# A change to a kernel

A Trainium2 kernel in raw Bass. Each change is traced through the code before it is run; then its result is given, and at the end why.

## The inputs

From the reference program:

~~~python
D_MODEL = 1024
BATCH = 1
SEQ = 1024
DEPTH = 1
DEC_BATCH = 1
DEC_SEQ = 64
PAST_LEN = 1024
CHUNK = 64
Q_BLOCK = 128
MIX_WIDTH = D_MODEL // 2
H_A = 4
DV_A = MIX_WIDTH // H_A
DK_A = DV_A // 2
QK_A = H_A * DK_A
GATE_RANK = 16
GATE_TAU = 16.0
H_B = 8
DH_B = MIX_WIDTH // H_B
N_BRANCH = 2
N_GROUPS = 4
EXPERTS_PER_GROUP = 8
N_EXPERTS = N_GROUPS * EXPERTS_PER_GROUP
TOP_K = 2
D_EXPERT = D_MODEL // 2
MOE_BLOCK = 128
RMS_EPS = 1e-6
SPLIT_POINTS = (QK_A, 2 * QK_A, 2 * QK_A + MIX_WIDTH, 2 * QK_A + 2 * MIX_WIDTH,
                2 * QK_A + 2 * MIX_WIDTH + GATE_RANK, 2 * QK_A + 3 * MIX_WIDTH + GATE_RANK,
                2 * QK_A + 4 * MIX_WIDTH + GATE_RANK, 2 * QK_A + 5 * MIX_WIDTH + GATE_RANK)
IN_WIDTH = 2 * QK_A + 5 * MIX_WIDTH + GATE_RANK + N_BRANCH * D_MODEL
kernel_name = 'gla_stickbreak_hmoe_stream_step'
_drawn_inputs = setup_inputs
def setup_inputs(seed: int = 0) -> dict:
    key = jax.random.key(seed)
    ks = jax.random.split(key, 24)
    f32 = jnp.float32
    def nrm(k, shape, scale):
        return jax.random.normal(k, shape, f32) * scale
    return {
        'x_prompt': nrm(ks[0], (BATCH, SEQ, D_MODEL), 1.0),
        'x_sample': nrm(ks[1], (DEC_BATCH, DEC_SEQ, D_MODEL), 1.0),
        'state_gla': nrm(ks[2], (DEPTH, DEC_BATCH, H_A, DK_A, DV_A), 0.5),
        'cache_sb_k': nrm(ks[3], (DEPTH, DEC_BATCH, PAST_LEN, H_B, DH_B), 1.0),
        'cache_sb_v': nrm(ks[4], (DEPTH, DEC_BATCH, PAST_LEN, H_B, DH_B), 1.0),
        'norm_mix_gain': 1.0 + nrm(ks[5], (DEPTH, D_MODEL), 0.02),
        'w_in': nrm(ks[6], (DEPTH, D_MODEL, IN_WIDTH), D_MODEL ** -0.5),
        'w_gla_gate_up': nrm(ks[7], (DEPTH, GATE_RANK, QK_A), GATE_RANK ** -0.5),
        'b_gla_gate': nrm(ks[8], (DEPTH, QK_A), 0.02),
        'gla_norm_gain': 1.0 + nrm(ks[9], (DEPTH, DV_A), 0.02),
        'w_branch': nrm(ks[10], (DEPTH, N_BRANCH, MIX_WIDTH, D_MODEL), MIX_WIDTH ** -0.5),
        'w_out': nrm(ks[11], (DEPTH, D_MODEL, D_MODEL), D_MODEL ** -0.5),
        'norm_ffn_gain': 1.0 + nrm(ks[12], (DEPTH, D_MODEL), 0.02),
        'w_router_group': nrm(ks[13], (DEPTH, D_MODEL, N_GROUPS), D_MODEL ** -0.5),
        'b_router_group': nrm(ks[14], (DEPTH, N_GROUPS), 0.01),
        'w_router_expert': nrm(ks[15], (DEPTH, D_MODEL, N_EXPERTS), D_MODEL ** -0.5),
        'b_router_expert': nrm(ks[16], (DEPTH, N_EXPERTS), 0.01),
        'w_exp_gate': nrm(ks[17], (DEPTH, N_EXPERTS, D_MODEL, D_EXPERT), D_MODEL ** -0.5),
        'w_exp_up': nrm(ks[18], (DEPTH, N_EXPERTS, D_MODEL, D_EXPERT), D_MODEL ** -0.5),
        'w_exp_down': nrm(ks[19], (DEPTH, N_EXPERTS, D_EXPERT, D_MODEL), D_EXPERT ** -0.5),
        'norm_final_gain': 1.0 + nrm(ks[20], (D_MODEL,), 0.02),
    }
def setup_inputs(seed=0):
    import zlib
    import numpy as np
    out = dict(_drawn_inputs(seed))
    spreads = {}
    factors = {'b_gla_gate': 6.45,
     'b_router_group': 4.42,
     'b_router_expert': 3.395,
     'norm_final_gain': 25.504,
     'gla_norm_gain': 3.158,
     'cache_sb_k': 2.791}
    for name, (base, spread) in spreads.items():
        noise = np.random.default_rng([zlib.crc32(name.encode()), seed]).standard_normal(out[name].shape)
        drawn = base * np.exp(spread * noise) if base else spread * noise
        out[name] = __import__('jax').numpy.asarray(drawn.astype(out[name].dtype))
    for name, factor in factors.items():
        out[name] = (out[name] * factor).astype(out[name].dtype)
    return out
~~~

## The kernel

This version passes the check below. Parts that the changes do not touch are left out, as marked.

~~~python
from contextlib import ExitStack
import numpy as np
import concourse.bass as bass
from concourse import mybir
P = 128
D = 1024
SEQ, DEC, PAST = 1024, 64, 1024
TILES = (SEQ + DEC + P - 1) // P
PROMPT_TILES = SEQ // P
ROWS = TILES * P
SAMPLE = TILES - 1
KD = D // P
MIX = D // 2
H_A, DV = 4, 128
DK = 64
# ... lines 16 to 20 left out
GROUPS, PER_GROUP, EXPERTS = 4, 8, 32
ROUTES = GROUPS + EXPERTS
FF = D // 2
EPS = 1e-6
N = 512
# ... lines 26 to 30 left out
ASSIGNED = 2 * (SEQ + DEC)
BLOCKS = EXPERTS + ASSIGNED // P
# ... lines 33 to 38 left out
I32 = mybir.dt.int32
# ... lines 40 to 53 left out
    def __init__(self, engine, sem, start=0):
        self.engine, self.sem, self.start, self.count = engine, sem, start, 0
# ... lines 56 to 68 left out
def constants_pool(pool, s, iota, tri, made, done):
# ... lines 70 to 84 left out
    for where, op, fill, base, step, mult in selects:
        pool.affine_select(out=where, in_=where, compare_op=op, fill=fill, base=base, pattern=[[step, P]],
                           channel_multiplier=mult).then_inc(done, 1)
    pool.iota(iota[:, 0:EXPERTS], pattern=[[1, EXPERTS]], base=0, channel_multiplier=0).then_inc(done, 1)
    pool.iota(iota[:, EXPERTS:], pattern=[[1, GROUPS]], base=0, channel_multiplier=0).then_inc(done, 1)
    pool.iota(s.assignment[:], pattern=[[P, TILES], [0, 2]], base=0, channel_multiplier=1).then_inc(done, 1)
def constants_vector(dve, s, iota, tri, done, cast):
    dve.wait_ge(done, 9)
# ... lines 93 to 98 left out
    dve.tensor_scalar(s.tri_mid[0:64, :], tri[0:64, :], -1 / GATE_TAU, None, ALU.add).then_inc(cast, 1)
    dve.tensor_copy(s.tri_mid[64:P, :], tri[64:P, :]).then_inc(cast, 1)
def mix_in(nc, s, io):
    SLICES, STAGES, BANKS = 12, 3, 2
# ... lines 103 to 220 left out
        at = ended["prep", m]
# ... lines 222 to 225 left out
        at = ended["z", u]
# ... lines 227 to 231 left out
        before = (pair - 1) * UNITS_PAIR
# ... lines 233 to 241 left out
        at = ended["gate", b]
# ... lines 243 to 248 left out
        before = ended["mix", t - 1] if t else ended["ends",] + 4.0
# ... lines 250 to 259 left out
    with ExitStack() as ctx:
        sb = lambda name, shape, dt=F32: ctx.enter_context(nc.sbuf_tensor(name, shape, dt))
        sem = semaphores(nc, ctx)
# ... lines 263 to 312 left out
        p_bank = ctx.enter_context(nc.psum_tensor("p_bank", [P, BANKS, N], F32))
# ... lines 314 to 401 left out
        def _(sp):
# ... lines 403 to 426 left out
            for _, kind, *what in sp_steps:
# ... lines 428 to 438 left out
                else:
# ... lines 440 to 478 left out
                    elif kind == "state_out":
                        (t,) = what
                        j, out = (1, io["gla_sample"]) if t == SAMPLE else (0, io["gla_prompt"])
                        rows = out.rearrange("a b h k v -> (a b h) k v")
                        sp.wait_ge(stated, t + 1)
                        for g in range(G):
                            for v in range(2):
                                sp.dma_start(rows[2 * g + v], state[v * DK:(v + 1) * DK, j, g]).then_inc(state_out, 16)
# ... lines 487 to 497 left out
        def slice_high(act, n):
            act.wait_ge(w_loaded[n % SLICES], 16 * (n // SLICES + 1))
            cols = slice_columns(n)
            act.activation(w_hi[:, n % SLICES, cols], w_raw[:, n % SLICES, cols], ACT.Copy).then_inc(w_high, 1)
        def ht_high_part(act, t):
            act.wait_ge(x_turned, t + 1)
            n = DEC if t == SAMPLE else P
            act.activation(ht_hi[:, :, t * P:t * P + n], turned_x[t % 2][:, :, 0:n], ACT.Copy).then_inc(ht_high, 1)
        @block.scalar
        def _(act):
# ... lines 508 to 528 left out
            for _, kind, *what in act_steps:
# ... lines 530 to 546 left out
                elif kind == "prep_high":
# ... lines 548 to 550 left out
                    act.activation(qk_hi[:, first * P:(first + n) * P], t_bank[:, prep_turn[m] % 2, 0:n * P],
                                   ACT.Copy).then_inc(qk_high, 1)
# ... lines 553 to 575 left out
                elif kind == "turned":
# ... lines 577 to 583 left out
                    for v in range(2):
                        rows = slice(v * DK, (v + 1) * DK)
                        act.activation(turned_q[rows, t % 2, v], blocks[rows, 0:G], ACT.Copy).then_inc(turned_out, 1)
                    act.activation(turned_k[:, t % 2], blocks[:, G:2 * G], ACT.Copy).then_inc(turned_out, 1)
# ... lines 588 to 599 left out
                else:
                    pair, part = what
                    act.wait_ge(attended, 2 * (pair * UNITS_PAIR + (UNITS_PAIR - 1 if part else FULL)) + 2)
                    if part == 0:
                        if pair:
                            act.wait_ge(o_stored, 16 * pair)
                        act.activation(o_nat[:, 0:PROMPT_TILES].rearrange("p t (h d) -> p h t d", d=DH),
                                       o_bank[:].rearrange("p h (t d) -> p h t d", d=DH), ACT.Copy).then_inc(o_moved, 1)
                    else:
                        act.activation(o_nat[:, SAMPLE].rearrange("p (h d) -> p h d", d=DH), o_bank[:, :, 0:DH],
                                       ACT.Copy).then_inc(o_moved, 1)
        def evacuate(dve, g):
            dve.wait_ge(product, g + 1)
            pos, t = groups[g]
            if ORDER[pos] == RANKS:
                if t == 2:
# ... lines 616 to 619 left out
                    dve.tensor_tensor(out, p_bank[0:RANK, g % BANKS, 0:DEC], out, ALU.add).then_inc(evacuated, 1)
# ... lines 621 to 627 left out
            if t == SAMPLE:
# ... lines 629 to 631 left out
                dve.tensor_tensor(out, p_bank[0:DEC, g % BANKS], out, ALU.add).then_inc(evacuated, 1)
# ... lines 633 to 643 left out
        def _(dve):
# ... lines 645 to 673 left out
            for _, kind, *what in dve_steps:
# ... lines 675 to 696 left out
                elif kind == "bias":
# ... lines 698 to 701 left out
                    dve.tensor_tensor(gate[:, at:at + width], gate_bank(b)[:, 0:width],
                                      bias[:].rearrange("p a n -> p (a n)")[:, 0:width], ALU.add).then_inc(biased, 1)
# ... lines 704 to 758 left out
                elif kind == "reduce":
                    (t,) = what
                    dve.wait_ge(squared_o, t + 1)
                    dve.tensor_reduce(stat_o[:, 0, t], square_o[:].rearrange("p (h v) -> p h v", v=DV), X,
                                      ALU.add).then_inc(summed_sq, 1)
                elif kind == "rescale":
# ... lines 765 to 768 left out
                    dve.tensor_tensor(normed_o[:].rearrange("p (h v) -> p h v", v=DV),
                                      o_bank[:, t % 2].rearrange("p (h v) -> p h v", v=DV),
                                      stat_o[:, 2, t].unsqueeze(2).to_broadcast([P, H_A, DV]), ALU.mult).then_inc(scaled_o, 1)
# ... lines 772 to 780 left out
        def _(pool):
# ... lines 782 to 791 left out
            for _, kind, *what in pool_steps:
# ... lines 793 to 806 left out
                elif kind == "root":
                    (t,) = what
                    pool.wait_ge(summed_sq, t + 1)
                    pool.tensor_scalar(stat_o[:, 1, t], stat_o[:, 0, t], 1.0 / DV, EPS, ALU.mult, ALU.add).then_inc(rooted_o, 1)
# ... lines 811 to 828 left out
        def turn(pe, t):
# ... lines 830 to 835 left out
        def multiply(pe, g, k):
# ... lines 837 to 846 left out
            if ORDER[pos] == RANKS and t == 2:
                out, rows = p_bank[:, g % BANKS, 0:P], rows_of(SAMPLE)
                pe.matmul(out, w_hi[:, j, 0:P], ht_hi[:, k, rows], start=(k == 0), stop=False)
                last = pe.matmul(out, w_lo[:, j, 0:P], ht_hi[:, k, rows], start=False, stop=(k == KD - 1))
            elif t == SAMPLE:
                out, rows = p_bank[:, g % BANKS], rows_of(SAMPLE)
                pe.matmul(out, ht_hi[:, k, rows], w_hi[:, j], start=(k == 0), stop=False)
                last = pe.matmul(out, ht_hi[:, k, rows], w_lo[:, j], start=False, stop=(k == KD - 1))
            elif ORDER[pos] == RANKS:
                width = width_of(g)
                out, rows = p_bank[:, g % BANKS, 0:width], slice(t * N, t * N + width)
# ... lines 858 to 860 left out
            else:
                out, rows = p_bank[:, g % BANKS], rows_of(t)
# ... lines 863 to 1029 left out
def merge(nc, s, io, sb, sem, banks, link):
# ... lines 1031 to 1054 left out
    both, both_last = sb("both", [P, EXPERTS], BF16), sb("both_last", [P, EXPERTS], BF16)
# ... lines 1056 to 1069 left out
    turn = banks[:, 4:6].rearrange("p b (k c) -> p (b k) c", c=P)
# ... lines 1071 to 1091 left out
    def load_tile(sp, t, kind, sample=False):
        if kind == "o":
            sp.dma_start(o_nat[:], io["mixed"][bass.ds(t * P, P), :]).then_inc(o_in, 16)
        elif kind == "gates":
            sp.dma_start(gates[:], io["projected"][bass.ds(t * P, P), COL_GATES:MAIN]).then_inc(gates_in, 16)
        else:
            src = io["x_rows"] if sample else io["x_prompt"]
            sp.dma_start(x_t[:], src[bass.ds(t * P, P), :]).then_inc(x_in, 16)
    def feed(sp, t, gates_next=True, o_after=True, output=True, x_next="prompt"):
# ... lines 1101 to 1106 left out
        if output:
            sp.wait_ge(x_done, t)
            sp.dma_start(io["x_mid"][bass.ds((t - 1) * P, P), :], x_new[:]).then_inc(x_stored, 16)
# ... lines 1110 to 1112 left out
            sp.dma_start(io["h_mid"][bass.ds((t - 1) * P, P), :], h_new[:]).then_inc(h_stored, 16)
# ... lines 1114 to 1127 left out
        feed(sp, 0, output=False)
# ... lines 1129 to 1134 left out
        feed(sp, SAMPLE, gates_next=False, o_after=False, x_next="sample")
        feed(sp, SAMPLE + 1, gates_next=False, o_after=False, x_next=None)
    def first_branch(pe, which):
        for k in range(which * KD // 2, (which + 1) * KD // 2):
            first, final = k % 4 == 0, k % 4 == 3
            pe.wait_ge(w_split, k + 1)
            for n in range(D // N):
                cols = slice(n * N, (n + 1) * N)
# ... lines 1143 to 1146 left out
    def branch(pe, which):
        for n in range(D // N):
            cols = slice(n * N, (n + 1) * N)
# ... lines 1150 to 1155 left out
    def turned(pe, source):
        for k in range(KD):
            last = pe.transpose(turn[:, k], source[:, k * P:(k + 1) * P], s.ident[:])
        return last
    def output_half(pe, n):
        cols = slice(n * N, (n + 1) * N)
# ... lines 1162 to 1246 left out
    def h_evac(act, t):
        act.wait_ge(h_turned_s, t + 1)
        act.activation(h_turned[:], turn[:], ACT.Copy).then_inc(h_out, 1)
    def odds_of(t):
        return (odds_last, pair_last) if isinstance(t, int) and t == SAMPLE else (odds, pair)
    def chance(act, t):
        act.wait_ge(hot_done, t + 1)
        odds, pair = odds_of(t)
        rel = s.group_rel[:, bass.ds(t, 1)].rearrange("p a g -> p (a g)")
        act.activation(odds[:, 0], rel, ACT.Sigmoid).then_inc(chances, 1)
        act.activation(odds[:, 1], rel, ACT.Sigmoid, scale=-1.0).then_inc(chances, 1)
        act.activation(pair[:, 0:1], s.gap[:, bass.ds(t, 1)], ACT.Sigmoid).then_inc(chances, 1)
        act.activation(pair[:, 1:2], s.gap[:, bass.ds(t, 1)], ACT.Sigmoid, scale=-1.0).then_inc(chances, 1)
    def step_act(act, t, branches=True, o_next=True, output=True, routes=True):
        if routes:
            h_evac(act, t - 2)
        if o_next:
            act.wait_ge(o_turned, t + 2)
            act.activation(o_hi[:], turn[:], ACT.Copy).then_inc(o_high, 1)
            act.wait_ge(gates_in, t * 16 + 32)
            act.activation(gates[:], gates[:], ACT.Sigmoid).then_inc(opened, 1)
        if branches:
            act.wait_ge(m_turned, t + 1)
            act.activation(m_hi[:], turn[:], ACT.Copy).then_inc(m_high, 1)
# ... lines 1271 to 1276 left out
    def scalar(act):
# ... lines 1278 to 1280 left out
        for j in range(PIECES):
            if j == 1:
                act.wait_ge(o_turned, 1)
                act.activation(o_hi[:], turn[:], ACT.Copy).then_inc(o_high, 1)
            if j == KD:
# ... lines 1286 to 1288 left out
                act.activation(o_hi[:], turn[:], ACT.Copy).then_inc(o_high, 1)
            if j == KD + KD // 2:
                act.wait_ge(m_turned, 1)
                act.activation(m_hi[:], turn[:], ACT.Copy).then_inc(m_high, 1)
            act.wait_ge(w_loaded[j], 16)
            act.activation(w_hi[j // KD][:, j % KD], w_raw[j // KD][:, j % KD],
                           ACT.Copy).then_inc(w_high, 1)
# ... lines 1296 to 1312 left out
        act.activation(opened_early[:], s.ident[:, 0:1], ACT.Silu)
    def first_peak(dve, chain, values, width, top, number, iota):
        chain.link(dve.tensor_reduce(top, values, X, ALU.max))
        chain.link(dve.scalar_tensor_tensor(cand[:, 0:width], values, top, iota, ALU.is_lt, ALU.add))
        chain.link(dve.tensor_reduce(number, cand[:, 0:width], X, ALU.min))
    def choose(dve, t, base):
# ... lines 1319 to 1321 left out
        chain.mark(dve.tensor_scalar(s.group_rel[:, bass.ds(t, 1)].rearrange("p a g -> p (a g)"), logits[:, EXPERTS:],
                                     peak[:, 0:1], None, ALU.subtract))
        chain.link(dve.tensor_scalar(group_hot[:], iota_g, peak[:, 1:2], MASKED, ALU.not_equal, ALU.mult))
        chain.link(dve.tensor_tensor(open_l[:].rearrange("p (g e) -> p g e", e=PER_GROUP),
                                     logits[:, 0:EXPERTS].rearrange("p (g e) -> p g e", e=PER_GROUP),
                                     group_hot[:].unsqueeze(2).to_broadcast([P, GROUPS, PER_GROUP]), ALU.add))
        for j in range(2):
            number = s.number[:, bass.ds(t * 2 + j, 1)]
            first_peak(dve, chain, open_l[:], EXPERTS, peak[:, 2 + j:3 + j], number, iota_e)
            hot = hot_rows[:, bass.ds(t * 2 + j, 1)].rearrange("p a e -> p (a e)")
            chain.link(dve.tensor_scalar(hot, iota_e, number, None, ALU.is_equal))
            if j == 0:
                chain.link(dve.scalar_tensor_tensor(open_l[:], hot, 3 * MASKED, open_l[:], ALU.mult, ALU.add))
        chain.mark(dve.tensor_tensor(s.gap[:, bass.ds(t, 1)], peak[:, 2:3], peak[:, 3:4], ALU.subtract))
        hots = hot_rows[:, bass.ds(t * 2, 2)]
        chain.link(dve.tensor_scalar(hots, hots, s.valid[:, bass.ds(t, 1)], None, ALU.mult))
        dve.tensor_tensor(both_of(t)[:], hot_rows[:, bass.ds(t * 2, 1)].rearrange("p a e -> p (a e)"),
                          hot_rows[:, bass.ds(t * 2 + 1, 1)].rearrange("p a e -> p (a e)"), ALU.add).then_inc(hot_done, 1)
        return chain.count
    def assign(dve, t, base, counts=y[:, 1, 0:2 * EXPERTS]):
        chain = Chain(dve, place_chain, base)
        dve.wait_ge(counted, t + 1)
        chain.link(dve.tensor_tensor(place[:], counts[:, 0:EXPERTS], s.carry[:], ALU.add))
        dve.tensor_tensor(s.carry[:], s.carry[:], counts[:, EXPERTS:], ALU.add).then_inc(counts_read, 1)
        chain.link(dve.tensor_tensor(picked[:], hot_rows[:, bass.ds(t * 2, 2)],
                                     place[:].unsqueeze(1).to_broadcast([P, 2, EXPERTS]), ALU.mult))
        at = s.at[:, bass.ds(t * 2, 2)]
        chain.link(dve.tensor_reduce(at, picked[:], X, ALU.add))
        chain.mark(dve.tensor_scalar(slot_f[:, 0], at, float(P), float(NOWHERE), ALU.is_ge, ALU.mult))
        chain.link(dve.scalar_tensor_tensor(slot_f[:, 1], s.number[:, bass.ds(t * 2, 2)], 64.0 * P, at, ALU.mult,
                                            ALU.add))
        dve.scalar_tensor_tensor(slot[:, bass.ds(t, 1)].rearrange("p a k -> p (a k)"), slot_f[:, 0],
                                 s.nowhere[:, bass.ds(t, 1)], slot_f[:, 1], ALU.add, ALU.add).then_inc(slots_ready, 1)
        return chain.count
    ROUTE_LINKS, PLACE_LINKS = 17, 5
    def read_logits(dve, t, out=route_out):
        dve.wait_ge(routed, t + 1)
        dve.tensor_tensor(logits[:], out, b_route[:], ALU.add).then_inc(logits_read, 1)
    def mix(dve, t):
# ... lines 1361 to 1366 left out
        dve.tensor_tensor(m[:], m[:], m_b[:], ALU.add).then_inc(m_done, 1)
    def step_dve(dve, t, branches=True, o_next=True, output=True, routes=True):
# ... lines 1369 to 1374 left out
        if o_next:
            dve.wait_ge(o_high, t + 2)
            dve.tensor_tensor(o_lo[:], turn[:], o_hi[:].bitcast(F32), ALU.subtract).then_inc(o_low, 1)
        if output:
# ... lines 1379 to 1381 left out
            dve.tensor_tensor(x_new[:], out[:], x_t[:], ALU.add).then_inc(x_done, 1)
        if branches:
            dve.wait_ge(m_high, t + 1)
            dve.tensor_tensor(m_lo[:], turn[:], m_hi[:].bitcast(F32), ALU.subtract).then_inc(m_low, 1)
        if output:
            dve.wait_ge(squared, t)
            dve.tensor_scalar(stat[:, 1:2], stat[:, 0:1], 1.0 / D, EPS, ALU.mult, ALU.add).then_inc(meaned, 1)
# ... lines 1389 to 1395 left out
    def share(dve, t):
# ... lines 1397 to 1401 left out
        chain.link(dve.tensor_reduce(total[:], odds[:, 0], X, ALU.add))
        chain.link(dve.reciprocal(total[:], total[:]))
        dve.tensor_scalar(entry[:, bass.ds(t, 1), :, 1].rearrange("p a k -> p (a k)"), pair[:], total[:, 0:1], None,
                          ALU.mult).then_inc(share_set, 1)
        assert chain.count == SHARE_LINKS
    def late(dve):
# ... lines 1408 to 1411 left out
        chain.link(dve.tensor_scalar(blocks_i[:], s.carry[:], float(P - 1), None, ALU.add))
        chain.link(dve.tensor_scalar(blocks_i[:], blocks_i[:], 7, None, ALU.arith_shift_right))
        chain.link(dve.tensor_scalar(extra, blocks_i[:], -1.0, 0.0, ALU.add, ALU.max))
        chain.link(dve.memset(zero, 0.0))
        chain.link(dve.tensor_tensor_scan(upto, extra, zero, zero[:, 0:1], ALU.add, ALU.add))
        chain.link(dve.tensor_tensor(start, upto, extra, ALU.subtract))
        chain.link(dve.tensor_scalar(start, start, float(EXPERTS - 1), float(P), ALU.add, ALU.mult))
        chain.link(dve.tensor_tensor(late_pick, hot_rows[:], start.unsqueeze(1).to_broadcast([P, 2 * TILES, EXPERTS]),
                                     ALU.mult))
        pick = late_f[:].rearrange("p t k -> p (t k)")
        chain.link(dve.tensor_reduce(pick, late_pick, X, ALU.add))
        chain.link(dve.tensor_tensor(pick, pick, s.at[:], ALU.add))
        early = late_pick[:, 0, 0:2 * TILES]
        chain.link(dve.tensor_scalar(early, s.at[:], float(P), float(NOWHERE), ALU.is_lt, ALU.mult))
        chain.link(dve.tensor_tensor(late_slot[:].rearrange("p t k -> p (t k)"), pick, early, ALU.add))
        more = BLOCKS + 1 - EXPERTS
        chain.link(dve.tensor_tensor(behind, upto[0:1, :].unsqueeze(1).to_broadcast([1, more, EXPERTS]),
                                     s.iota[0:1, 0:more].unsqueeze(2).to_broadcast([1, more, EXPERTS]), ALU.is_le))
        chain.link(dve.tensor_reduce(owner_f[:, EXPERTS:], behind, X, ALU.add))
        chain.link(dve.tensor_scalar(owner_f[:, EXPERTS:], owner_f[:, EXPERTS:], float(EXPERTS - 1), None, ALU.min))
        chain.link(dve.tensor_copy(owner_f[:, 0:EXPERTS], s.iota[0:1, 0:EXPERTS]))
        chain.link(dve.tensor_copy(s.owner[:, 0:BLOCKS + 1], owner_f[:]))
        pairs = s.owner[:, BLOCKS + 1:BLOCKS + 2]
        chain.link(dve.tensor_scalar(pairs, upto[0:1, EXPERTS - 1:EXPERTS], 1.0, None, ALU.add))
        dve.tensor_scalar(pairs, pairs, 1, None, ALU.arith_shift_right).then_inc(late_ready, 1)
    def scatter(pool, slots, t, done):
        rows = DEC if t == SAMPLE else P
        for j in range(2):
            pool.indirect_dma_start(io["slot_table"], bass.IndirectOffsetOnAxis(ap=slots[0:rows, t, j:j + 1], axis=0),
                                    entry[0:rows, t, j], None, bounds_check=SLOTS - 1,
                                    oob_is_err=False).then_inc(done, 16)
    def vector(dve):
# ... lines 1444 to 1446 left out
        for j in range(PIECES):
            if j == 1:
                dve.wait_ge(o_high, 1)
                dve.tensor_tensor(o_lo[:], turn[:], o_hi[:].bitcast(F32), ALU.subtract).then_inc(o_low, 1)
            if j == KD:
                mix(dve, 0)
                dve.wait_ge(o_high, 2)
                dve.tensor_tensor(o_lo[:], turn[:], o_hi[:].bitcast(F32), ALU.subtract).then_inc(o_low, 1)
# ... lines 1455 to 1457 left out
            if j == KD + KD // 2:
                dve.wait_ge(m_high, 1)
                dve.tensor_tensor(m_lo[:], turn[:], m_hi[:].bitcast(F32), ALU.subtract).then_inc(m_low, 1)
# ... lines 1461 to 1468 left out
        dve.tensor_tensor(x_new[:], out[:], x_t[:], ALU.add).then_inc(x_done, 1)
        dve.wait_ge(squared, TILES)
        dve.tensor_scalar(stat[:, 1:2], stat[:, 0:1], 1.0 / D, EPS, ALU.mult, ALU.add).then_inc(meaned, 1)
# ... lines 1472 to 1501 left out
    def late_scatter(pool):
        pool.wait_ge(late_ready, 1)
        more = pool.value_load(s.owner[0:1, BLOCKS + 1:BLOCKS + 2])
# ... lines 1505 to 1514 left out
def experts(nc, s, io, sb, sem, banks, link):
# ... lines 1516 to 1518 left out
    LATER = BLOCKS + 1 - EXPERTS
# ... lines 1520 to 1523 left out
    x_nat = s.place(nc, "x_nat", [P, D], F32, 24 * N)[:]
    y_out = s.place(nc, "y_out", [P, D], F32, 24 * N + D)[:]
    x_second = s.place(nc, "x_second", [P, D], F32, 24 * N + 2 * D)[:]
    opened = s.place(nc, "opened", [P, FF], F32, 24 * N + 3 * D)
    hidden = s.place(nc, "hidden", [P, FF], F32, 24 * N + 3 * D + FF)
    x_hi = s.place(nc, "x_hi", [P, KD, P], F32R, 4 * KD * D + 8 * D)
    x_lo = s.place(nc, "x_lo", [P, KD, P], F32R, 4 * KD * D + 9 * D)
# ... lines 1531 to 1545 stand in the diff
        sem("later_in"), sem("later_turned"), sem("later_frame"), sem("later_share"))
    rows_zeroed = sem("rows_zeroed")
    loaded = (s.first_loaded, [sem(f"we_loaded_odd{j}") for j in range(6)])
    high = [sem(f"we_high{j}") for j in range(6)]
    split = [sem(f"we_split{j}") for j in range(6)]
    first_gathered, gathered, x_turned, x_high, x_low = sem("first_gathered"), sem("gathered"), sem("x_turned"), sem("x_high"), sem("x_low")
    gu_used, d_used = sem("gu_used"), sem("d_used")
    gate_open, a_done, a_turned, a_high, a_low = (sem("gate_open"), sem("a_done"), sem("a_turned"), sem("a_high"),
                                                  sem("a_low"))
    y_moved, y_scattered = sem("y_moved"), sem("y_scattered")
    gather_set, scatter_set = sem("gather_set"), sem("scatter_set")
    gather_begun, scatter_begun, rows_begun, slots_begun = sem("gather_begun"), sem("scatter_begun"), sem("rows_begun"), sem("slots_begun")
    def count_of(engine):
# ... lines 1559 to 1567 stand in the diff
    def load_gates(sp, b, odd, expert):
        for j in (G0, U0, G1, U1):
            sp.wait_ge(gu_used, b * 4 + (j - 3))
            load_piece(sp, j, odd, expert)
    def load_downs(sp, b, odd, expert):
# ... lines 1573 to 1575 left out
    def owner_of(sp, b):
        return sp.value_load(s.owner[0:1, bass.ds(b, 1)], min_val=0, max_val=EXPERTS - 1)
    def sync(sp):
        sp.wait_ge(link.out_done, TILES)
        sp.wait_ge(link.x_done, TILES)
        for j in (G0, U0, G1, U1):
# ... lines 1582 to 1589 stand in the diff
        load_gates(sp, 3, 1, 3)
        load_downs(sp, 2, 0, 2)
        end = count_of(sp)
        with sp.Fori(4, end, 2) as i:
            for b, odd in ((i, 0), (i + 1, 1)):
                load_gates(sp, b, odd, owner_of(sp, b))
                load_downs(sp, b - 1, 1 - odd, owner_of(sp, b - 1))
# ... lines 1597 to 1610 stand in the diff
        last.then_inc(x_turned, 1)
    def gate_up(pe, i, odd, rows_next=x_nat):
        pe.wait_ge(x_low, i + 1)
        pe.wait_ge(a_done, i)
        for j in (G0, U0, G1, U1):
            pe.wait_ge(split[j], i + 2)
            for kk in range(HALF):
                k = (j // 2) * HALF + kk
                cols = slice(kk * FF, (kk + 1) * FF)
# ... lines 1620 to 1626 left out
    def down(pe, i, odd, last_block=False):
# ... lines 1628 to 1630 left out
        for half, j in enumerate((G0, U0) if last_block else (D0, D1)):
            pe.wait_ge(split[j], i + (3 if last_block else 2))
            for kk in range(2):
                k = half * 2 + kk
                for n in range(2):
                    cols = slice(kk * D + n * N, kk * D + (n + 1) * N)
                    out = y[:, n * N:(n + 1) * N]
                    pe.matmul(out, a_hi[:, k], w_hi[:, j, cols], start=(k == 0), stop=False)
                    pe.matmul(out, a_hi[:, k], w_lo[odd][:, D0 + half, cols], start=False, stop=False)
                    last = pe.matmul(out, a_lo[:, k], w_hi[:, j, cols], start=False, stop=(k == FK - 1))
            last.then_inc(d_used, 1)
    def turn_hidden(pe, i):
        pe.wait_ge(a_done, i + 1)
        pe.wait_ge(a_low, i)
        for k in range(FK):
            last = pe.transpose(turn_a[:, k], hidden[:, k * P:(k + 1) * P], s.ident[:])
        last.then_inc(a_turned, 1)
    def tensor(pe):
# ... lines 1649 to 1657 stand in the diff
        gate_up(pe, 0, 0, x_second)
        turn_hidden(pe, 0)
        gate_up(pe, 1, 1)
        down(pe, 0, 0)
# ... lines 1662 to 1667 stand in the diff
            for b, odd in ((i, 0), (i + 1, 1)):
                gate_up(pe, b, odd)
                down(pe, b - 1, 1 - odd)
                turn_hidden(pe, b)
        gate_up(pe, end - 2, 0)
# ... lines 1673 to 1675 left out
        link.spread_rows(pe, banks[:, 7, 0:P])
        down(pe, end - 2, 0)
        turn_hidden(pe, end - 1)
        link.shared_rows(pe, y_out, turn_x)
        down(pe, end - 1, 1, last_block=True)
    def high_part(act, j, b, odd):
# ... lines 1682 to 1686 left out
        act.activation(w_hi[:, j], w_raw[odd][:, j], ACT.Copy).then_inc(high[j], 1)
    def last_high(act, j, slot, end):
        act.wait_ge(loaded[1][j], end * 8)
        act.wait_ge(gu_used, end * 4 + (slot + 1))
        act.activation(w_hi[:, slot], w_raw[1][:, j], ACT.Copy).then_inc(high[slot], 1)
    def first_high(act, j):
        act.wait_ge(s.first_loaded[j], 16)
        act.activation(w_hi[:, j], w_raw[0][:, j], ACT.Copy).then_inc(high[j], 1)
    def zero_rows(pool):
        pool.memset(x_nat, 0.0).then_inc(rows_zeroed, 1)
        pool.memset(x_second, 0.0).then_inc(rows_zeroed, 1)
        pool.wait_ge(rows_zeroed, 2)
    link.first_high, link.zero_rows = first_high, zero_rows
    link.x_second, link.x_nat, link.y_out = x_second, x_nat, y_out
    def rows_high(act, i):
        act.wait_ge(x_turned, i + 1)
        act.wait_ge(gu_used, i * 4 + 4)
        act.activation(x_hi[:], turn_x[:], ACT.Copy).then_inc(x_high, 1)
# ... lines 1705 to 1707 left out
        act.activation(opened[:], gu[:, 0], ACT.Silu).then_inc(gate_open, 1)
    def hidden_high(act, i):
        act.wait_ge(a_turned, i + 1)
        act.wait_ge(d_used, i * 2 + 2)
        act.activation(a_hi[:], turn_a[:], ACT.Copy).then_inc(a_high, 1)
# ... lines 1713 to 1719 stand in the diff
            hidden_high(act, i - 1)
            if y_before:
                move_y(act, i - 2, first_y)
            if first_down:
# ... lines 1724 to 1733 left out
            high_part(act, U1, i + 1, 1 - odd)
        if not before:
            first_high(act, D0)
        else:
# ... lines 1738 to 1757 stand in the diff
            for b, odd in ((i, 1), (i + 1, 0)):
                block_act(act, b, odd)
        move_y(act, end - 3)
        hidden_high(act, end - 2)
# ... lines 1762 to 1767 left out
        move_y(act, end - 2, done=link.prev_moved)
# ... lines 1769 to 1790 left out
    def block_dve(dve, i, odd, before=True, more=True):
# ... lines 1792 to 1802 left out
    def vector(dve):
# ... lines 1804 to 1811 left out
        block_dve(dve, 0, 0, before=False)
        link.late(dve)
        end = count_of(dve)
# ... lines 1815 to 1821 left out
        link.slot_lists(dve, frame[:, bass.ds(end - 2, 2)], share[:, bass.ds(end - 2, 2)])
        hide(dve, end - 1)
        low_part(dve, D1, end, 1, U0)
        link.match_slots(dve, banks[:, 7, 0:P])
# ... lines 1826 to 1834 left out
        for o in range(7, TILES):
            link.norm_rows(dve, o)
        link.norm_slots(dve, 0)
        link.norm_slots(dve, 1)
# ... lines 1839 to 1869 stand in the diff
        link.late_scatter(pool)
        pool.dma_start(later[:], io["slot_table"][EXPERTS * P:SLOTS, :].rearrange("(b p) a -> b p a", p=P)).then_inc(
            later_in, 16)
        set_gather(pool, 3)
        gather(pool, 3)
        pool.wait_ge(later_frame, 1)
        set_gather(pool, 4)
        end = count_of(pool)
# ... lines 1878 to 1881 left out
            set_gather(pool, i + 3)
        scatter_y(pool, end - 5)
        gather(pool, end - 1)
        set_scatter(pool, end - 4)
# ... lines 1886 to 1892 stand in the diff
    ORDER = (SAMPLE, *range(SAMPLE))
    rows = [link.x_second] + [s.place(nc, f"x_final{o}", [P, D], F32, (o - 1) * D)[:] for o in range(1, TILES)]
    x_slots, out_slots = [link.m_b[:], link.x_nat], [link.h_new[:], link.y_out]
    square, gain = link.m, link.gain
    stat = sb("stat_final", [P, 3, TILES + 2])
    at, at_prompt, at_sample = sb("slot_at", [P, 2], I32), sb("slot_at_prompt", [P, 2], I32), sb("slot_at_sample", [P, 2], I32)
    weight, number, only, shifted = (sb("slot_weight", [P, 2]), sb("slot_number", [P, 2]), sb("slot_only", [P, 2]),
                                     sb("slot_shifted", [P, 2]))
# ... lines 1901 to 1905 left out
    listed, list_chain, spread_turned = sem("slots_listed"), sem("slot_list_chain"), sem("spread_turned")
# ... lines 1907 to 1917 left out
    def load_rows(sp, orders):
        for o in orders:
            t, h = ORDER[o], height(o)
            sp.dma_start(rows[o][0:h], io["x_mid"][t * P:t * P + h, :]).then_inc(x_in[o], 16)
    def sync(sp):
        for o, t in enumerate(ORDER):
            sp.wait_ge(normed, o + 1)
            if t == SAMPLE:
                sp.dma_start(io["y_sample"][0], rows[o][0:DEC]).then_inc(sample_rows, 16)
            else:
                sp.dma_start(io["y_prompt"][0, t * P:(t + 1) * P, :], rows[o]).then_inc(prompt_rows, 16)
# ... lines 1929 to 1931 left out
    def square_of(act, order, x, column, h=P):
# ... lines 1933 to 1935 left out
        act.activation(stat[0:h, 1, column:column + 1], stat[0:h, 0, column:column + 1], ACT.Copy, bias=EPS).then_inc(meaned, 1)
    def square_rows(act, o):
        act.wait_ge(x_in[o], 16)
        square_of(act, SQUARES[o], rows[o][0:height(o)], o, height(o))
    def square_slots(act, w):
        act.wait_ge((prev_added, last_added)[w], 1)
        square_of(act, SQUARES[f"slots{w}"], x_slots[w], TILES + w)
    lists = Link()
    def slot_lists(dve, frames, shares):
        chain = lists.chain = Chain(dve, list_chain)
        dve.tensor_copy(weight[:], shares).then_inc(listed, 1)
        dve.tensor_copy(at[:], frames).then_inc(listed, 1)
        chain.link(dve.tensor_copy(number[:], frames))
        dve.tensor_copy(spread[:], number[:, 1:2].to_broadcast([P, P])).then_inc(listed, 1)
    def match_slots(dve, spread_t):
# ... lines 1951 to 1956 left out
        chain.link(dve.scalar_tensor_tensor(only[:, 0:1], twice[:], float(NOWHERE), number[:, 0:1], ALU.mult, ALU.add))
        dve.tensor_copy(at_prompt[:], only[:]).then_inc(placed, 1)
        chain.link(dve.tensor_scalar(shifted[:], only[:], float(SEQ), float(NOWHERE), ALU.is_lt, ALU.mult))
        chain.link(dve.tensor_tensor(shifted[:], shifted[:], only[:], ALU.add))
        dve.tensor_scalar(at_sample[:], shifted[:], float(SEQ), None, ALU.subtract).then_inc(placed, 1)
    def spread_rows(pe, spread_t):
        pe.wait_ge(listed, 3)
        pe.transpose(spread_t, spread[:], s.ident[:]).then_inc(spread_turned, 1)
# ... lines 1965 to 1971 left out
    def add_prev(dve):
        dve.wait_ge(slots_in[0], 16)
        dve.wait_ge(prev_moved, 1)
        dve.tensor_tensor(x_slots[0], x_slots[0], link.y_out, ALU.add).then_inc(prev_added, 1)
    def add_shared(dve, shared):
        dve.wait_ge(slots_in[1], 16)
        dve.wait_ge(shared_done, 1)
        dve.tensor_tensor(x_slots[1], x_slots[1], shared.rearrange("p k c -> p (k c)"), ALU.add).then_inc(shared_added, 1)
    def add_last(dve, y):
        dve.wait_ge(shared_added, 1)
        dve.scalar_tensor_tensor(x_slots[1], y[:], weight[:, 1:2], x_slots[1], ALU.mult, ALU.add).then_inc(last_added, 1)
    def norm_rows(dve, o):
        if o == 0:
            dve.wait_ge(gain_in, 16)
        h = slice(0, height(o))
        dve.wait_ge(rooted, SQUARES[o] + 1)
        dve.scalar_tensor_tensor(rows[o][h], rows[o][h], stat[h, 2, o:o + 1], gain[h], ALU.mult, ALU.mult).then_inc(normed, 1)
    def norm_slots(dve, w):
        column = TILES + w
        dve.wait_ge(rooted, SQUARES[f"slots{w}"] + 1)
# ... lines 1992 to 2001 left out
    def gpsimd(pool, last_frame, last_prompt, last_sample):
        def gather_slots(w):
            pool.indirect_dma_start(x_slots[w], None, io["x_mid"], bass.IndirectOffsetOnAxis(ap=at[:, w:w + 1], axis=0),
                                    bounds_check=last_frame, oob_is_err=False).then_inc(slots_in[w], 16)
        def store_slots(w, out, where, last):
            pool.indirect_dma_start(out, bass.IndirectOffsetOnAxis(ap=where[:, w:w + 1], axis=0), out_slots[w], None,
                                    bounds_check=last, oob_is_err=False).then_inc(slots_stored, 16)
        pool.wait_ge(listed, 3)
# ... lines 2010 to 2034 left out
def feed_forward(nc, s, io):
    with ExitStack() as ctx:
        sb = lambda name, shape, dt=F32: ctx.enter_context(nc.sbuf_tensor(name, shape, dt))
        sem = semaphores(nc, ctx)
# ... lines 2039 to 2041 left out
        banks = ctx.enter_context(nc.psum_tensor("banks_ffn", [P, 8, N], F32))
        link = Link()
        merge_sync, merge_tensor, merge_scalar, merge_vector, merge_gpsimd = merge(nc, s, io, sb, sem, banks, link)
        expert_sync, expert_tensor, expert_scalar, expert_vector, expert_gpsimd = experts(nc, s, io, sb, sem, banks, link)
# ... lines 2046 to 2071 left out
SCRATCH = {"projected": ((ROWS, MAIN), F32), "x_rows": ((ROWS, D), F32), "mixed": ((ROWS, D), F32),
           "x_mid": ((ROWS, D), F32), "h_mid": ((ROWS, D), F32), "slot_table": ((SLOTS, 2), F32)}
class Shared:
    def __init__(self, nc, ctx):
        sb = lambda name, shape, dt=F32: ctx.enter_context(nc.sbuf_tensor(name, shape, dt))
        self.ident, self.ident_b = sb("ident", [P, P]), sb("ident_b", [P, P], BF16)
# ... lines 2078 to 2083 left out
        self.assignment, self.rank_t = sb("assignment", [P, TILES, 2], I32), sb("rank_t", [RANK, ROWS])
        self.group_rel, self.gap = sb("group_rel", [P, TILES, GROUPS]), sb("gap", [P, TILES])
        self.number, self.at, self.carry = sb("number", [P, 2 * TILES]), sb("at", [P, 2 * TILES]), sb("carry", [P, EXPERTS])
        self.first_loaded = [ctx.enter_context(nc.semaphore(f"we_first_loaded{j}")) for j in range(6)]
        self.owner = sb("owner", [1, BLOCKS + 2], I32)
# ... lines 2089 to 2092 left out
    io = {**ins, **outs, **scratch}
# ... lines 2094 to 2103 left out
def laid_out(inputs):
# ... lines 2105 to 2107 left out
    w_main = np.concatenate([w_in[:, :lr], w_in[:, lr + RANK:]], axis=1)
    w_main = np.ascontiguousarray(w_main.reshape(D, CHUNKS, N).transpose(1, 0, 2)).reshape(CHUNKS * D, N)
    pieces = np.empty((EXPERTS, 6, P, 4 * N), np.float32)
    halves = pieces[:, 0:4].reshape(EXPERTS, 2, 2, P, 4, FF)
    for which, name in enumerate(("w_exp_gate", "w_exp_up")):
        halves[:, :, which] = a[name].reshape(EXPERTS, 2, 4, P, FF).transpose(0, 1, 3, 2, 4)
    pieces[:, 4:6] = a["w_exp_down"].reshape(EXPERTS, 2, 2, P, D).transpose(0, 1, 3, 2, 4).reshape(EXPERTS, 2, P, 2 * D)
    pieces = pieces.reshape(EXPERTS * 6 * P, 4 * N)
    return {
# ... lines 2117 to 2122 left out
        "w_router": np.concatenate([a["w_router_expert"][0], a["w_router_group"][0]], axis=1),
# ... lines 2124 to 2139 left out
~~~

## The check

Each version is built for the chip and then run in the instruction-level simulator with its race detector on. The run must end, and the outputs must be finite and agree with the reference within bounds. A version can fail by a data race, a semaphore race, a deadlock, NaN or inf, wrong values, a read of memory that it has not written, or a refusal by the build. The simulator fills memory that was never written with NaN and refuses most reads of bytes that still belong to an earlier tile.

## Change 1, to the kernel above

~~~diff
--- before.py
+++ after.py
@@ -1531,15 +1531,17 @@
     a_hi = s.place(nc, "a_hi", [P, FK, P], F32R, 4 * KD * D + 10 * D)
     a_lo = s.place(nc, "a_lo", [P, FK, P], F32R, 4 * KD * D + 10 * D + FF)
     table, later = sb("table", [EXPERTS, P, 2]), sb("later", [LATER, P, 2])
-    spread_table, slots_spread = sb("spread_table", [EXPERTS, 2, P]), sem("slots_spread")
     frame, share = sb("frame", [P, BLOCKS + 1], I32), sb("share", [P, BLOCKS + 1])
-    gather_at, scatter_at = sb("gather_at", [P, 1], I32), sb("scatter_at", [P, 1], I32)
+    half_frame = sb("half_frame", [P // 2, 2, BLOCKS + 1], I32)
+    gather_at, scatter_at = sb("gather_at", [P // 2, 2], I32), sb("scatter_at", [P // 2, 2], I32)
     gu = banks[:, 0:2]
     y = banks[:, 2:4].rearrange("p b n -> p (b n)")
     turn_x = banks[:, 4:6].rearrange("p b (k c) -> p (b k) c", c=P)
     turn_a = banks[:, 6].rearrange("p (k c) -> p k c", c=P)
     listed = banks[:, 7, 0:2 * EXPERTS].rearrange("p (a e) -> p a e", a=2)
     listed_later = banks[:, 7, 2 * EXPERTS:2 * EXPERTS + 2 * LATER].rearrange("p (a e) -> p a e", a=2)
+    halves = banks[0:P // 2, 7, P:P + 2 * EXPERTS].rearrange("p (a e) -> p a e", a=2)
+    halves_later = banks[0:P // 2, 7, 2 * P:2 * P + 2 * LATER].rearrange("p (a e) -> p a e", a=2)
     table_in, table_turned, frame_ready, share_ready = (
         sem("table_in"), sem("table_turned"), sem("frame_ready"), sem("share_ready"))
     later_in, later_turned, later_frame, later_share = (
@@ -1559,9 +1561,6 @@
         engine.wait_ge(link.late_ready, 1)
         pairs = engine.value_load(s.owner[0:1, BLOCKS + 1:BLOCKS + 2], min_val=0, max_val=(BLOCKS + 1 - EXPERTS) // 2)
         return pairs * 2 + EXPERTS
-    def spread_slots(act):
-        act.activation(spread_table[:].rearrange("b a (lane turn) -> b a lane turn", lane=16),
-                       table[:].rearrange("b (turn lane) a -> b a lane turn", lane=16), ACT.Copy).then_inc(slots_spread, 1)
     def load_piece(sp, j, odd, expert):
         _, source = expert_piece(s, io, j, expert)
         sp.dma_start(w_raw[odd][:, j], source).then_inc(loaded[odd][j], 16)
@@ -1582,8 +1581,8 @@
             load_piece(sp, j, 1, 1)
         sp.wait_ge(link.scattered, 16 * 2 * TILES)
         sp.dma_start(table[:], io["slot_table"][0:EXPERTS * P, :].rearrange("(b p) a -> b p a", p=P)).then_inc(table_in, 16)
-        sp.wait_ge(first_gathered, 16)
-        sp.wait_ge(gathered, 16)
+        sp.wait_ge(first_gathered, 32)
+        sp.wait_ge(gathered, 32)
         for j in (D0, D1):
             load_piece(sp, j, 1, 1)
         load_gates(sp, 2, 0, 2)
@@ -1597,14 +1596,14 @@
         load_downs(sp, end - 1, 1, owner_of(sp, end - 1))
         sp.wait_ge(gu_used, end * 4)
         sp.sem_inc(rows_begun, 1)
-        sp.wait_ge(y_scattered, end * 16 - 32)
+        sp.wait_ge(y_scattered, end * 32 - 64)
         sp.sem_inc(rows_begun, 1)
         link.load_rows(sp, range(TILES))
     def turn_rows(pe, i, rows=x_nat, first=False):
         if first:
-            pe.wait_ge(first_gathered, 16)
+            pe.wait_ge(first_gathered, 32)
         else:
-            pe.wait_ge(gathered, i * 16)
+            pe.wait_ge(gathered, i * 32)
             pe.wait_ge(x_low, i)
         for k in range(KD):
             last = pe.transpose(turn_x[:, k], rows[:, k * P:(k + 1) * P], s.ident[:])
@@ -1649,9 +1648,12 @@
         pe.sem_inc(gu_used, 4)
         pe.sem_inc(d_used, 2)
         pe.wait_ge(link.x_done, TILES)
-        pe.wait_ge(slots_spread, 1)
+        pe.wait_ge(table_in, 16)
         for a in range(2):
-            pe.transpose(listed[:, a], spread_table[:, a], s.ident[0:EXPERTS, 0:EXPERTS]).then_inc(table_turned, 1)
+            slots = slice(a * (P // 2), (a + 1) * (P // 2))
+            pe.transpose(halves[:, a], table[:, slots, 0], s.ident[0:EXPERTS, 0:EXPERTS]).then_inc(table_turned, 1)
+        for a in range(2):
+            pe.transpose(listed[:, a], table[:, :, a], s.ident[0:EXPERTS, 0:EXPERTS]).then_inc(table_turned, 1)
         keep_awake(pe, s, link.unread, 30)
         turn_rows(pe, 0, first=True)
         keep_awake(pe, s, link.unread, 14)
@@ -1662,6 +1664,8 @@
         turn_hidden(pe, 1)
         pe.wait_ge(later_in, 16)
         for a in range(2):
+            slots = slice(a * (P // 2), (a + 1) * (P // 2))
+            pe.transpose(halves_later[:, a], later[:, slots, 0], s.ident[0:LATER, 0:LATER]).then_inc(later_turned, 1)
             pe.transpose(listed_later[:, a], later[:, :, a], s.ident[0:LATER, 0:LATER]).then_inc(later_turned, 1)
         end = count_of(pe)
         with pe.Fori(2, end - 2, 2) as i:
@@ -1713,7 +1717,7 @@
     def move_y(act, i, first=False, done=None):
         act.wait_ge(d_used, i * 2 + 4)
         if not first:
-            act.wait_ge(y_scattered, i * 16)
+            act.wait_ge(y_scattered, i * 32)
         act.activation(y_out, y[:], ACT.Copy, scale=share[:, bass.ds(i, 1)]).then_inc(done or y_moved, 1)
     def block_act(act, i, odd, before=True, y_before=True, first_y=False, more=True, first_down=False):
         if before:
@@ -1738,20 +1742,21 @@
             high_part(act, D0, i, odd)
     def scalar(act):
         act.sem_inc(y_moved, 1)
-        act.wait_ge(table_in, 16)
-        spread_slots(act)
         act.wait_ge(table_turned, 2)
-        act.activation(frame[:, 0:EXPERTS], listed[:, 0], ACT.Copy).then_inc(frame_ready, 1)
+        act.activation(half_frame[:, :, 0:EXPERTS], halves, ACT.Copy).then_inc(frame_ready, 1)
+        act.wait_ge(table_turned, 4)
+        act.activation(frame[:, 0:EXPERTS], listed[:, 0], ACT.Copy).then_inc(share_ready, 1)
         act.activation(share[:, 0:EXPERTS], listed[:, 1], ACT.Copy).then_inc(share_ready, 1)
         act.wait_ge(link.x_stored, 16 + 16 * TILES)
         rows_high(act, 0)
         block_act(act, 0, 0, before=False, y_before=False)
         block_act(act, 1, 1, y_before=False, first_down=True)
-        act.wait_ge(later_turned, 2)
-        act.activation(frame[:, EXPERTS:], listed_later[:, 0], ACT.Copy).then_inc(later_frame, 1)
+        act.wait_ge(later_turned, 4)
+        act.activation(half_frame[:, :, EXPERTS:], halves_later, ACT.Copy).then_inc(later_frame, 1)
+        act.activation(frame[:, EXPERTS:], listed_later[:, 0], ACT.Copy).then_inc(later_share, 1)
         act.activation(share[:, EXPERTS:], listed_later[:, 1], ACT.Copy).then_inc(later_share, 1)
-        act.wait_ge(share_ready, 1)
-        act.wait_ge(later_share, 1)
+        act.wait_ge(share_ready, 2)
+        act.wait_ge(later_share, 2)
         block_act(act, 2, 0, first_y=True)
         end = count_of(act)
         with act.Fori(3, end - 1, 2) as i:
@@ -1839,31 +1844,36 @@
     def gpsimd(pool):
         last_frame = pool.to_reg(SEQ + DEC - 1)
         def gather_rows(pool, at, rows, done=gathered):
-            pool.indirect_dma_start(rows, None, io["h_mid"], bass.IndirectOffsetOnAxis(ap=at, axis=0),
-                                    bounds_check=last_frame, oob_is_err=False).then_inc(done, 16)
+            for a in range(2):
+                half = slice(a * (P // 2), (a + 1) * (P // 2))
+                pool.indirect_dma_start(rows[half], None, io["h_mid"], bass.IndirectOffsetOnAxis(ap=at[:, a], axis=0),
+                                        bounds_check=last_frame, oob_is_err=False).then_inc(done, 16)
         def set_gather(pool, i):
-            pool.wait_ge(gathered, i * 16 - 16)
-            pool.tensor_copy(gather_at[:], frame[:, bass.ds(i, 1)]).then_inc(gather_set, 1)
+            pool.wait_ge(gathered, i * 32 - 32)
+            pool.tensor_copy(gather_at[:].unsqueeze(2), half_frame[:, :, bass.ds(i, 1)]).then_inc(gather_set, 1)
         def gather(pool, i):
             pool.wait_ge(gather_set, i - 1)
             pool.wait_ge(x_turned, i)
             pool.sem_inc(gather_begun, 1)
-            gather_rows(pool, gather_at[:], x_nat)
+            gather_rows(pool, gather_at[:].unsqueeze(2), x_nat)
         def set_scatter(pool, i, first=False):
             if not first:
-                pool.wait_ge(y_scattered, i * 16)
-            pool.tensor_copy(scatter_at[:], frame[:, bass.ds(i, 1)]).then_inc(scatter_set, 1)
+                pool.wait_ge(y_scattered, i * 32)
+            pool.tensor_copy(scatter_at[:].unsqueeze(2), half_frame[:, :, bass.ds(i, 1)]).then_inc(scatter_set, 1)
         def scatter_y(pool, i):
             pool.wait_ge(scatter_set, i + 1)
             pool.wait_ge(y_moved, i + 2)
             pool.sem_inc(scatter_begun, 1)
-            pool.indirect_dma_start(io["x_mid"], bass.IndirectOffsetOnAxis(ap=scatter_at[:], axis=0), y_out, None,
-                                    bounds_check=last_frame, oob_is_err=False, compute_op=ALU.add).then_inc(y_scattered, 16)
+            for a in range(2):
+                half = slice(a * (P // 2), (a + 1) * (P // 2))
+                pool.indirect_dma_start(io["x_mid"], bass.IndirectOffsetOnAxis(ap=scatter_at[:, a:a + 1], axis=0),
+                                        y_out[half], None, bounds_check=last_frame, oob_is_err=False,
+                                        compute_op=ALU.add).then_inc(y_scattered, 16)
         pool.wait_ge(frame_ready, 1)
         pool.wait_ge(link.h_stored, 16 + 16 * TILES)
         pool.wait_ge(link.x_stored, 16 + 16 * TILES)
-        gather_rows(pool, frame[:, 0:1], x_nat, first_gathered)
-        gather_rows(pool, frame[:, 1:2], x_second)
+        gather_rows(pool, half_frame[:, :, 0:1], x_nat, first_gathered)
+        gather_rows(pool, half_frame[:, :, 1:2], x_second)
         set_scatter(pool, 0, first=True)
         set_gather(pool, 2)
         gather(pool, 2)
@@ -1886,7 +1896,7 @@
         scatter_y(pool, end - 4)
         set_scatter(pool, end - 3)
         scatter_y(pool, end - 3)
-        pool.wait_ge(y_scattered, end * 16 - 32)
+        pool.wait_ge(y_scattered, end * 32 - 64)
         pool.sem_inc(slots_begun, 1)
     return sync, tensor, scalar, vector, gpsimd
 def final(nc, s, io, sb, sem, link):
~~~

### Trace

Step 1. Inventory of the diff, in order.
- Declarations: `spread_table` and `slots_spread` go. `half_frame` [64, 2, 50] I32 arrives, `gather_at` and `scatter_at` become [64, 2], and `halves` and `halves_later` are views of PSUM bank 7.
- `spread_slots` is removed.
- sync: `first_gathered` and `gathered` waits go from 16 to 32. The `y_scattered` wait becomes `end * 32 - 64`.
- `turn_rows`: 32, and `i * 32`.
- tensor: waits `table_in`, then two `halves` transposes, then two `listed` transposes. Four later transposes.
- `move_y`: `i * 32`.
- scalar: `half_frame` after `table_turned` 2, `frame` and `share` after 4. Later copies after 4, and `share_ready` and `later_share` waited at 2.
- gpsimd: each gather and scatter is split into two 64-partition DMAs, and its waits are doubled.

Step 2. Shapes and space. BLOCKS = 32 + 2176 // 128 = 49, so LATER = 18. In bank 7, `listed` takes columns 0-63, `listed_later` 64-99, `halves` 128-191 and `halves_later` 256-291. All are disjoint and below 512. `halves[:, a]` is [64, 32], and its input `table[:, slots, 0]` is [32, 64] with a step of 2, starting at partition 0. The ACT copy is [64, 2, 32] on both sides. `spread_table` frees 1024 bytes per partition and `half_frame` takes 400, so space shrinks.

Step 3. Does the removed permutation break the match of rows and weights? The old order put slot turn*16+lane at partition lane*8+turn. Now `frame[p, b]` and `share[p, b]` both hold slot p. `half_frame[p, a, b]` holds slot 64a+p, and `rows[half]` for a=1 starts at partition 64. Row 64+p therefore gets the index of slot 64+p and the weight `share[64+p]`. The mapping is consistent, also for the later blocks.

Step 4. Offset shapes. For the first gathers, `half_frame[:, :, 0:1][:, a]` is [64, 1]. `gather_at[:].unsqueeze(2)[:, a]` is [64, 1], and `scatter_at[:, a:a + 1]` is the same. The copies into them are [64, 2, 1] on both sides. Each offset list has as many partitions as its data half.

Step 5. Gather counts. Block 0 raises `first_gathered` to 32 and block 1 raises `gathered` to 32. `turn_rows(1)` needs 32. `set_gather(2)` needs 32, `gather(2)` brings 64, and `turn_rows(2)` needs 64. At block 20, `turn_rows` needs 640, which is 20 gathers of 32. Could a later gather's increments fill the count? `gather(i+1)` waits `x_turned` at i+1, which follows the turning of block i, so only the two wanted halves are in flight. The last, `gather(end - 1)`, brings (end-1)*32, which is what that block's turning needs.

Step 6. Scatter counts. `set_scatter(i)` and `move_y(i)` need i*32, which is scatters 0 to i-1 complete. Scatter 0 gives 32, and `set_scatter(1)` needs 32. With end = 40, scatters 0 to 37 give 1216, and `end * 32 - 64` is 1216. The loop body between the shown pool lines is left out.

Step 7. Do the two accumulating halves of one scatter touch one x_mid row? A block belongs to one expert and a token's two choices differ, because `open_l` is masked after j=0. A token therefore stands at most once in a block, and empty slots fall outside `bounds_check`. The next scatter waits for the copy made after both halves complete. No accumulate meets another on one row.

Step 8. Waits lost with `slots_spread`. That wait put PE behind ACT's merge work. Now PE waits `table_in`, which sync starts only after `link.scattered` reaches 16*2*TILES. Those scatters carry shares computed from ACT's `chance`, which stands behind the last `h_evac`. `turn_rows(0)` further needs `first_gathered`, and through it `frame_ready` from ACT. The overwriting of banks 4-5 stays ordered.

Step 9. Readers of `frame` and `share`. ACT waits `share_ready` 2 and `later_share` 2 before `block_act(2)`. `slot_lists` on DVE comes after the last blocks, which depend on ACT outputs issued later. The pool reads `half_frame` columns 0 to 3 after `frame_ready` and column 4 onward after `later_frame`. Each has a producer.

Step 10. Bank 7 at the first turning. PE issues four transposes into it, each with `.then_inc(table_turned, 1)`. Increments 1 and 2 come from `halves`, 3 and 4 from `listed`. ACT runs:
`act.wait_ge(table_turned, 2)`
`act.activation(half_frame[:, :, 0:EXPERTS], halves, ACT.Copy)`
Only after that copy comes `act.wait_ge(table_turned, 4)`. What keeps transposes 3 and 4 away from the copy? PE has no wait between the loops. Nothing from this ACT copy reaches PE before `turn_rows(0)`, which follows all four.

Step 11. Bytes and banks there. `halves` covers columns 128-191 on partitions 0-63. `listed` covers columns 0-63 on partitions 0-127. The bytes are disjoint, so values would be right if the memory served both. But both are bank 7, in quadrants 0 and 1. The Trainium skill's PSUM page says a TensorE write and a ScalarE read in one bank and quadrant collide even at disjoint columns, raise an error and can corrupt the read. Its rule is to guard by bank × quadrant, not by address. Before the change, ACT read bank 7 only after both transposes had finished. Now PE writes the bank with no order against the read.

Step 12. The later turning. PE makes four transposes and ACT waits `later_turned` 4 before any copy. PE's next writes to bank 7 are `spread_rows`, near the end. No collision arises here. `keep_awake` writes `link.unread`, whose bank is left out.

Step 13. Weighing. Semaphore counts, the mapping and the shapes hold. No deadlock shows, because PE needs nothing from these ACT copies for the four transposes. The one fault found is the unordered pair in bank 7: ACT's read of `halves` against PE's writes of `listed`. It is met before the first gather. The doubt is whether the detector judges this pair by bank or by bytes, and by order or by actual overlap, since the transposes are short. The forecast is a PSUM bank conflict, with a pass as the main alternative.

Verdict before the run: it fails with a data race (chance of passing: 40 in 100).

### Result

The version failed with a data race.

~~~text
PsumBankConflict: PSUM bank conflict (core 0): Activation READ(banks_ffn) and the earlier PE WRITE(banks_ffn) both use PSUM bank 7, partitions 0-31, and nothing orders them: the earlier instruction is PE instruction #5062 and engine Activation is only synchronized with PE instructions through #5060.
Prior Instruction I-9241 :  PE Matmult out=[dt.float32@banks_ffn_set+3616:[[4096, 128], [1, 32]]] in=[dt.float32@ident_set:[[128, 32], [1, 32]], dt.float32@table_set+1:[[256, 32], [2, 128]]] start_tensor_calc=True stop_tensor_calc=True is_transpose=True tile_size=(32, 128) tile_position=(0, 0)  update:S[table_turned]++1
Current Instruction I-10067 : ACT Activation wait:S[table_turned]>=2 out=[dt.int32@half_frame_set:[[100, 64], [50, 2], [1, 32]]] in=[dt.float32@banks_ffn_set+3712:[[4096, 64], [1, 64]], 0, 1, 0] func=ActivationFunctionType.Copy  update:S[frame_ready]++1
~~~

## Trying a fix

Steps 10 and 11 found this. Offset 3616 is `listed[:, 1]` at column 32 of bank 7, PE #5062; 3712 is `halves` at column 128. `table_turned` at 2 orders Activation only through #5060. The first copy must wait for 4.

~~~diff
--- before.py
+++ after.py
@@ -1743,7 +1743,6 @@
     def scalar(act):
         act.sem_inc(y_moved, 1)
-        act.wait_ge(table_turned, 2)
+        act.wait_ge(table_turned, 4)
         act.activation(half_frame[:, :, 0:EXPERTS], halves, ACT.Copy).then_inc(frame_ready, 1)
-        act.wait_ge(table_turned, 4)
         act.activation(frame[:, 0:EXPERTS], listed[:, 0], ACT.Copy).then_inc(share_ready, 1)
         act.activation(share[:, 0:EXPERTS], listed[:, 1], ACT.Copy).then_inc(share_ready, 1)
~~~

All four transposes increment `table_turned` and need nothing from these copies, so waiting for 4 orders every bank 7 read and cannot deadlock. The later turning already waits for 4. No count or space changes. What remains is a fault hidden behind the first gather: the split DMAs, the unordered accumulating halves into `x_mid`, or a left-out loop line whose count was not doubled. The printed counts agree, so a pass is likely. Chance of passing: 80 in 100.

The patched version passed the check.

The run confirms that the wait at 4 removes the reported conflict and that nothing behind the first gather fails, in the simulator and not on a chip. The patch cures the fault and gives up the overlap of the `half_frame` copy with the `listed` transposes, and so the early `frame_ready`. "orders every bank 7 read" goes too far: it orders ACT's reads of the first turning. The later turning has its own wait, `act.wait_ge(later_turned, 4)`.

## Why change 1 failed

The deciding rule is the message's, and the PSUM page of the Trainium skill states it too: two engines must be ordered per bank and quadrant, not per address. Before the change these lines were protected because ACT's wait for 2 covered both transposes that PE then made into the bank.

On a chip, the PSUM page has a TensorE write beside a ScalarE read in one bank and quadrant raise `PSUM_COLLISION`, and the read may return wrong data, here gather and scatter indices. Nothing prevents that overlap; whether the timing meets it was not run.

The trace in hindsight. The forecast before the first run was right. Step 10 decided it by placing the wait at 2 between the `halves` and `listed` transposes, and step 11 applied the rule per bank and quadrant although the columns differ. Recounted: LATER is 50 - 32 = 18, `half_frame` takes 2 × 50 × 4 = 400 bytes, and 40 × 32 - 64 = 1216 = 38 × 32.

Step 9 places `slot_lists` too late: the printed `link.slot_lists(...)` stands before `hide(dve, end - 1)`, so not after the last block. What orders its reads of `frame` and `share` after ACT's copies must be an earlier wait of DVE on ACT, for blocks from 2 on, and those calls are partly left out. Step 6 and, in step 8, the place of `chance` behind the last `h_evac` also rest partly on left-out lines. The doubt in step 13 is settled: the detector judges by bank and partitions and by missing order, with disjoint bytes no defence. The pass of the patched version, which keeps the split gathers, scatters and doubled counts, agrees with steps 3 to 8 and with the finding of step 9 that each read has its producer.

To carry over. When a change adds PE writes to a PSUM bank that another engine reads, check that the reader's semaphore value covers every PE write to that bank and quadrant not otherwise ordered with the read, not only the writes that produce the columns it reads.
